# A change to a kernel

A Trainium2 kernel in Tile for eight cores. Each change is traced through the code before it is run; then its result is given, and at the end why.

## The inputs

From the reference program:

~~~python
D_MODEL = 1024
BATCH = 1
SEQ = 2048
DEPTH = 1
HEAD_DIM = 64
N_ATTN_HEADS = 8
N_KV_HEADS = 2
N_GMLP_GROUPS = 8
GMLP_GROUP_DIM = 64
ATTN_WIDTH = N_ATTN_HEADS * HEAD_DIM
KV_WIDTH = N_KV_HEADS * HEAD_DIM
GMLP_WIDTH = N_GMLP_GROUPS * GMLP_GROUP_DIM
MIX_WIDTH = ATTN_WIDTH + GMLP_WIDTH
IN_WIDTH = ATTN_WIDTH + 2 * KV_WIDTH + 2 * GMLP_WIDTH
WINDOW = 128
BLOCK = 128
CHUNK = 128
N_BUCKETS = 32
MAX_DISTANCE = 128
D_FF = -(-8 * D_MODEL // (3 * 256)) * 256
ALPHA = (2 * DEPTH) ** 0.25
BETA = (8 * DEPTH) ** -0.25
LN_EPS = 1e-5
NEG_INF = -1e30
kernel_name = "hymba_gmlp_swa_sink_deepnorm_adaln"
_first_inputs = setup_float32
_narrow_inputs = setup_float32
~~~

The reference program's inputs, by name, type and shape, before any split over the cores:

~~~text
x: bfloat16 [1, 2048, 1024]
c: bfloat16 [1, 1024]
rel_bias: bfloat16 [32, 8]
w_ada: bfloat16 [1, 1024, 6144]
b_ada: bfloat16 [1, 6144]
w_in: bfloat16 [1, 1024, 1792]
b_in: bfloat16 [1, 1792]
attn_sinks: bfloat16 [1, 8]
gmlp_ln_g: bfloat16 [1, 512]
gmlp_ln_b: bfloat16 [1, 512]
gmlp_w_s: bfloat16 [1, 8, 128, 128]
gmlp_b_s: bfloat16 [1, 8, 128]
attn_out_g: bfloat16 [1, 512]
gmlp_out_g: bfloat16 [1, 512]
w_out: bfloat16 [1, 1024, 1024]
ln1_g: bfloat16 [1, 1024]
ln1_b: bfloat16 [1, 1024]
w_gate_up: bfloat16 [1, 1024, 5632]
w_down: bfloat16 [1, 2816, 1024]
ln2_g: bfloat16 [1, 1024]
ln2_b: bfloat16 [1, 1024]
~~~

## The kernel

This version passes the check below.

~~~python
import math
import numpy as np
import ml_dtypes
import concourse.bass as bass
import concourse.tile as tile
from concourse import mybir
BF = mybir.dt.bfloat16
F32 = mybir.dt.float32
ALU = mybir.AluOpType
ACT = mybir.ActivationFunctionType
AX = mybir.AxisListType
D = 1024
KC = 8
FF = 2816
NF = 22
ALPHA = 2.0 ** 0.25
EPS = 1e-5
NEG = -1e30
GROUPS = [list(range(8))]
CORES = ("core_a", "core_b", "hbm")
def input_shard_spec():
    return {"c": (None, CORES), "w_ada": (None, CORES, None)}
def _bucket(n):
    n = np.maximum(np.asarray(n), 0)
    nf = np.maximum(n, 16).astype(np.float32)
    large = 16 + (np.log(nf / np.float32(16)) / math.log(8.0) * 16).astype(np.int32)
    large = np.minimum(large, 31)
    return np.where(n < 16, n, large)
def _consts():
    bf = ml_dtypes.bfloat16
    sq = np.zeros((128, 256), np.float32)
    sq[:, 0:128] = np.eye(128)
    sq[:, 128:256] = np.triu(np.ones((128, 128)))
    small = np.zeros((36, 384 + 512 + 4 + 512), np.float32)
    for k in range(384):
        d = k - 127
        small[_bucket(d) if 0 <= d < 128 else 32, k] = 1.0
    for g in range(8):
        small[g, 384 + g * 64 : 384 + (g + 1) * 64] = 1.0
    for r in range(36):
        small[r, 896 + r % 4] = 1.0
        small[r, 900 + (r % 4) * 128 : 900 + (r % 4 + 1) * 128] = 1.0
    halo = np.zeros((8, 1), np.float32)
    halo[0, 0] = NEG
    return sq.astype(bf), small.astype(bf), halo
def kernel(tc, ins, outs):
    nc = tc.nc
    out = outs[0]
    sq_np, small_np, halo_np = _consts()
    sq_d = nc.inline_tensor(sq_np, name="csq")
    small_d = nc.inline_tensor(small_np, name="csmall")
    halo_d = nc.inline_tensor(halo_np, name="chalo")
    def row(name, lo=0, n=None):
        a = ins[name][0:1, :]
        return a if n is None else a[:, lo : lo + n]
    def dap(name, off, ap):
        return bass.AP(ins[name], off, ap)
    SYNC = mybir.DependencyInfo(mybir.DependencyClass.Sync, mybir.DependencyReason.DATA)
    def after(inst, gate):
        tc.add_manual_dep(inst.ins, gate.ins.name, SYNC, reason="load order")
        return inst
    bulk = []
    def load(dst, src, gate=None, depth=3):
        d = nc.sync.dma_start(out=dst, in_=src)
        if gate is not None:
            after(d, gate)
        elif len(bulk) >= depth:
            after(d, bulk[-depth])
        bulk.append(d)
        return d
    with (
        tc.tile_pool(name="pers", bufs=1) as pp,
        tc.tile_pool(name="wg", bufs=8) as pwg,
        tc.tile_pool(name="wo", bufs=1) as pwo,
        tc.tile_pool(name="zz", bufs=2) as pz,
        tc.tile_pool(name="sm", bufs=2) as psm,
        tc.tile_pool(name="ps", bufs=8, space=bass.MemoryType.PSUM) as pps,
        tc.tile_pool(name="dr", bufs=1, space=bass.MemoryType.DRAM) as pdr,
        tc.manual_schedule(),
    ):
        def bank(dt=F32, n=None, name="bank"):
            return pps.tile([128, n or (512 if dt == F32 else 1024)], dt, name=name, tag="bank")
        early = tc.tile_pool(name="early", bufs=1)
        pe_ = early.__enter__()
        cT = pp.tile([128, 1], BF, name="cT")
        nc.sync.dma_start(out=cT[:], in_=dap("c", 0, [[1, 128], [1, 1]]))
        wadaA = pwg.tile([128, 2048], BF, name="wadaA", tag="wgu")
        nc.sync.dma_start(out=wadaA[:], in_=ins["w_ada"][0, :, 0:2048])
        sq = pp.tile([128, 256], BF, name="sq")
        nc.scalar.dma_start(out=sq[:], in_=sq_d[:, :])
        ident = sq[:, 0:128]
        triu = sq[:, 128:256]
        small = pp.tile([36, 1412], BF, name="small")
        nc.scalar.dma_start(out=small[:], in_=small_d[:, :])
        sc = pp.tile([128, 1], BF, name="sc")
        nc.scalar.activation(sc[:], cT[:], ACT.Silu)
        pid = nc.sync.partition_id()
        own = pid * 256
        prev = ((pid + 7) % 8) * 256 + 128
        x = pp.tile([128, 2, 1024], BF, name="x")
        xh = pe_.tile([128, 1024], BF, name="xh")
        nc.sync.dma_start(out=x[:], in_=ins["x"][0, bass.ds(own, 256), :].rearrange("(b p) d -> p b d", p=128))
        nc.sync.dma_start(out=xh[:], in_=ins["x"][0, bass.ds(prev, 128), :])
        recvA = pp.tile([36, 512], BF, name="recvA")
        recvB = pp.tile([36, 2, 512], BF, name="recvB")
        nc.sync.dma_start(out=recvA[32:36, :], in_=dap("b_ada", 0, [[512, 4], [1, 512]]))
        ws = pwg.tile([128, 8, 128], BF, name="ws", tag="wgu")
        rel = pp.tile([33, 8], BF, name="rel")
        ones = pp.tile([1, 128], BF, name="ones")
        mhalf = pp.tile([128, 8], F32, name="mhalf")
        scr = pp.tile([128, 32], BF, name="scr")
        nc.vector.memset(rel[32:33, :], NEG)
        nc.vector.memset(ones[:], 1.0)
        nc.vector.memset(mhalf[:], -0.5)
        nc.sync.dma_start(out=rel[0:32, :], in_=ins["rel_bias"][:, :])
        brow = pp.tile([1, 1152], BF, name="brow")
        nc.sync.dma_start(out=brow[:], in_=row("b_in", 640, 1152))
        nc.vector.tensor_copy(scr[:], sc[:].to_broadcast([128, 32]))
        def ada_mm(src):
            p = bank(name="ada")
            for j in range(4):
                nc.tensor.matmul(p[32 * j : 32 * j + 32, :], scr[:], src[:, 512 * j : 512 * j + 512],
                                 start=True, stop=True, tile_position=(0, 32 * j))
            return p
        modA = pe_.tile([128, 512], BF, name="modA")
        p = ada_mm(wadaA)
        gateA = nc.vector.tensor_copy(modA[:], p[:])
        with tc.collective(replica_groups=GROUPS, shared_outs=[recvA[0:32, :]], sems=1) as cc:
            (s0,) = cc.sems
            inc = cc.remote_dma_broadcast_einops(recvA[0:32, :], modA[0:128:32, :], remote_sem=s0,
                                                 repeat="R j f -> S (R j) f")
            cc.wait_inc(s0, inc, acquire=[recvA[0:32, :]])
        winv = ins["w_in"][0].rearrange("(k p) n -> p k n", p=128)
        win = pe_.tile([128, KC, 1792], BF, name="win")
        wqr = pwg.tile([128, KC, 512], BF, name="wqr", tag="wgu")
        wadaB = pwg.tile([128, 2, 2048], BF, name="wadaB", tag="wgu")
        wo = pwo.tile([128, KC, 1024], BF, name="wo", tag="wo")
        H0, H1 = slice(0, 4), slice(4, 8)
        load(win[:, H0, 1280:1792], winv[:, H0, 1280:1792], gate=gateA)
        load(win[:, H1, 1280:1792], winv[:, H1, 1280:1792])
        nc.sync.dma_start(out=ws[:], in_=ins["gmlp_w_s"][0].rearrange("g t s -> t g s"))
        load(win[:, H0, 768:1280], winv[:, H0, 768:1280])
        load(win[:, H1, 768:1280], winv[:, H1, 768:1280])
        hT = pe_.tile([128, KC, 384], BF, name="hT")
        for b in (1, 2, 0):
            p = bank(BF, name="xTp")
            src = xh if b == 0 else x[:, b - 1, :]
            for k in range(KC):
                nc.tensor.transpose(p[:, k * 128 : (k + 1) * 128], src[:, k * 128 : (k + 1) * 128], ident)
            dst = hT[:, :, b * 128 : (b + 1) * 128]
            pv3 = p[:].rearrange("p (k t) -> p k t", k=KC)
            if b == 2:
                nc.scalar.activation(dst, pv3, ACT.Copy)
            else:
                nc.vector.tensor_copy(dst, pv3)
        pb = bank(name="pbias")
        nc.tensor.matmul(pb[0:8, 0:384], rel[:], small[0:33, 0:384], start=True, stop=True)
        eb = pp.tile([8, 384], BF, name="eb")
        nc.scalar.activation(eb[:], pb[0:8, 0:384], ACT.Copy)
        edr = pdr.tile([8, 384], BF, name="edr")
        nc.sync.dma_start(out=edr[:], in_=eb[:])
        load(win[:, :, 512:768], winv[:, :, 512:768])
        hmask = pp.tile([128, 1], F32, name="hmask")
        nc.sync.dma_start(out=hmask[:], in_=halo_d[bass.ds(pid, 1), :].to_broadcast([128, 1]))
        sink = pp.tile([128, 8], BF, name="sink")
        nc.sync.dma_start(out=sink[:], in_=dap("attn_sinks", 0, [[0, 128], [1, 8]]))
        bq = pp.tile([128, 5], BF, name="bq")
        nc.sync.dma_start(out=bq[0:64, 0:4], in_=dap("b_in", 0, [[1, 64], [64, 4]]))
        nc.sync.dma_start(out=bq[64:128, 0:4], in_=dap("b_in", 256, [[1, 64], [64, 4]]))
        nc.sync.dma_start(out=bq[:, 4:5], in_=dap("b_in", 512, [[1, 128], [1, 1]]))
        bias = pe_.tile([128, 8, 256], BF, name="bias")
        edr_ap = edr[:]
        nc.sync.dma_start(out=bias[:], in_=bass.AP(edr_ap.tensor, edr_ap.offset, [[1, 128], [384, 8], [1, 256]]))
        lng = pp.tile([128, 2, 512], BF, name="lng")
        nc.sync.dma_start(out=lng[:, 0, :], in_=dap("gmlp_ln_g", 0, [[0, 128], [1, 512]]))
        nc.sync.dma_start(out=lng[:, 1, :], in_=dap("gmlp_ln_b", 0, [[0, 128], [1, 512]]))
        bs = pp.tile([8, 128], BF, name="bs")
        nc.sync.dma_start(out=bs[:], in_=ins["gmlp_b_s"][0])
        wadaBv = ins["w_ada"][0, :, 2048:6144].rearrange("p (s n) -> p s n", s=2)
        load(wadaB[:, 0, :], wadaBv[:, 0, :])
        load(wadaB[:, 1, :], wadaBv[:, 1, :])
        nc.sync.dma_start(out=recvB[32:36, :, :], in_=dap("b_ada", 2048, [[512, 4], [2048, 2], [1, 512]]))
        load(wqr[:, H0, :], winv[:, H0, 0:512])
        load(wqr[:, H1, :], winv[:, H1, 0:512])
        og = pp.tile([128, 8], BF, name="og")
        nc.sync.dma_start(out=og[:, 0:4], in_=dap("attn_out_g", 0, [[1, 128], [128, 4]]))
        nc.sync.dma_start(out=og[:, 4:8], in_=dap("gmlp_out_g", 0, [[1, 128], [128, 4]]))
        wov = ins["w_out"][0].rearrange("(k p) n -> p k n", p=128)
        for k in (4, 6, 0, 2):
            load(wo[:, k : k + 2, :], wov[:, k : k + 2, :])
        l1c = pp.tile([128, 2, 8], BF, name="l1c")
        nc.sync.dma_start(out=l1c[:, 0, :], in_=dap("ln1_g", 0, [[1, 128], [128, 8]]))
        nc.sync.dma_start(out=l1c[:, 1, :], in_=dap("ln1_b", 0, [[1, 128], [128, 8]]))
        wguv = ins["w_gate_up"][0].rearrange("(k p) n -> p k n", p=128)
        wgu = []
        def load_wgu(pool, g, **kw):
            t = pool.tile([128, KC, 512], BF, name=f"wgu{g}", **kw)
            load(t[:, :, 0:256], wguv[:, :, g * 256 : (g + 1) * 256])
            load(t[:, :, 256:512], wguv[:, :, FF + g * 256 : FF + (g + 1) * 256])
            wgu.append(t)
        lnb = {}
        def load_rows(*names):
            for nm in names:
                lnb[nm] = pp.tile([128, 1024], BF, name="bc_" + nm)
                nc.sync.dma_start(out=lnb[nm][:], in_=dap(nm, 0, [[0, 128], [1, 1024]]))
        for g in range(8):
            load_wgu(pwg, g, tag="wgu")
            if g == 3:
                load_rows("ln1_g", "ln1_b")
        load_rows("ln2_g", "ln2_b")
        pm = bank(name="pmA")
        pmv = pm[:, 0:16].rearrange("p (i j) -> p i j", i=4)
        for i in range(4):
            nc.tensor.matmul(pmv[:, i, :], recvA[:, i * 128 : (i + 1) * 128], small[0:36, 896:900], start=True, stop=True)
        mA = pp.tile([128, 16], F32, name="mA")
        pmr = pm[:, 0:16].rearrange("p (i j) -> p j i", i=4)
        mAv = mA[:].rearrange("p (j i) -> p j i", j=4)
        nc.vector.tensor_copy(mAv[:, 0:2, :], pmr[:, 0:2, :])
        nc.vector.tensor_scalar(mAv[:, 2:4, :], pmr[:, 2:4, :], 1.0, None, ALU.add)
        for k in range(KC):
            if k % 3 == 2:
                nc.scalar.activation(hT[:, k, :], hT[:, k, :], ACT.Identity, scale=mA[:, 8 + k : 9 + k], bias=mA[:, k : k + 1])
            else:
                nc.vector.tensor_scalar(hT[:, k, :], hT[:, k, :], mA[:, 8 + k : 9 + k], mA[:, k : k + 1], ALU.mult, ALU.add)
        def rsqrt(dst, src, scale, eps=EPS):
            n = src.shape[-1]
            t = psm.tile([128, 8], F32, name="rs", tag="rs")
            nc.vector.tensor_scalar(t[:, 0:n], src, scale, eps, ALU.mult, ALU.add)
            nc.gpsimd.tensor_tensor(dst, t[:, 0:n], mhalf[:, 0:n], ALU.pow)
        def proj_g(b, what):
            p = bank(name="pg")
            lo = 768 + what * 512
            for k in range(KC):
                nc.tensor.matmul(p[:], hT[:, k, 128 + b * 128 : 256 + b * 128], win[:, k, lo : lo + 512],
                                 start=(k == 0), stop=False)
            nc.tensor.matmul(p[:], ones[:], brow[:, 128 + what * 512 : 640 + what * 512], start=False, stop=True)
            t = pe_.tile([128, 512], BF, name=f"gel{b}{what}")
            nc.scalar.activation(t[:], p[:], ACT.Gelu_apprx_tanh)
            return t
        def g3(t):
            return t[:].rearrange("p (g c) -> p g c", g=8)
        def bc64(t):
            return t[:].unsqueeze(2).to_broadcast([128, 8, 64])
        def gmlp_norm(b, gv):
            gsum = psm.tile([128, 8], F32, name="gsum", tag="gsum")
            nc.vector.tensor_reduce(gsum[:], g3(gv), AX.X, ALU.add)
            mean = psm.tile([128, 8], F32, name="mean", tag="mean")
            nc.vector.tensor_scalar(mean[:], gsum[:], 1.0 / 64, None, ALU.mult)
            vn = pe_.tile([128, 512], BF, name=f"vn{b}")
            nc.vector.tensor_tensor(g3(vn), g3(gv), bc64(mean), ALU.subtract)
            sqv = pe_.tile([128, 512], BF, name=f"sqv{b}", tag="sqv")
            nc.vector.tensor_tensor(sqv[:], vn[:], vn[:], ALU.mult)
            gvar = psm.tile([128, 8], F32, name="gvar", tag="gvar")
            nc.vector.tensor_reduce(gvar[:], g3(sqv), AX.X, ALU.add)
            grs = psm.tile([128, 8], F32, name="grs", tag="grs")
            rsqrt(grs[:], gvar[:], 1.0 / 64)
            return vn, grs
        def gmlp_affine(vn, grs):
            nc.vector.tensor_tensor(g3(vn), g3(vn), bc64(grs), ALU.mult)
            nc.vector.tensor_tensor(vn[:], vn[:], lng[:, 0, :], ALU.mult)
            nc.vector.tensor_tensor(vn[:], vn[:], lng[:, 1, :], ALU.add)
        vb = [proj_g(0, 1), proj_g(1, 1)]
        wsT = pe_.tile([128, 8, 128], BF, name="wsT")
        p = bank(BF, name="wsp")
        for g in range(8):
            nc.tensor.transpose(p[:, g * 128 : (g + 1) * 128], ws[:, g, :], ident)
        nc.vector.tensor_tensor(wsT[:], p[:].rearrange("p (g t) -> p g t", g=8),
                                triu.unsqueeze(1).to_broadcast([128, 8, 128]), ALU.mult)
        ub = [proj_g(0, 0), proj_g(1, 0)]
        vg = [gmlp_norm(b, vb[b]) for b in range(2)]
        modB = pe_.tile([128, 2, 512], BF, name="modB")
        pB = [ada_mm(wadaB[:, s, :]) for s in range(2)]
        for s in range(2):
            nc.scalar.activation(modB[:, s, :], pB[s][:], ACT.Copy)
        with tc.collective(replica_groups=GROUPS, shared_outs=[recvB[0:32]], sems=1) as cc:
            (s0,) = cc.sems
            inc = cc.remote_dma_broadcast_einops(recvB[0:32], modB[0:128:32], remote_sem=s0,
                                                 repeat="R j s f -> S (R j) s f")
            cc.wait_inc(s0, inc, acquire=[recvB[0:32]])
        nsink = pp.tile([128, 8], F32, name="nsink")
        bqf = pp.tile([128, 5], F32, name="bqf")
        ogf = pp.tile([128, 8], F32, name="ogf")
        nc.vector.tensor_copy(bqf[:], bq[:])
        nc.vector.tensor_scalar(nsink[:].rearrange("p (i g u) -> p g i u", g=2, i=2),
                                sink[:].rearrange("p (g i u) -> p g i u", g=2, i=2), -1.0, None, ALU.mult)
        kT = pe_.tile([128, 384], BF, name="kT")
        p = bank(name="pk")
        for k in range(KC):
            nc.tensor.matmul(p[:, 0:384], win[:, k, 512:640], hT[:, k, :], start=(k == 0), stop=(k == KC - 1))
        nc.scalar.activation(kT[:], p[:, 0:384], ACT.Identity, bias=bqf[:, 4:5])
        v = pe_.tile([128, 3, 128], BF, name="v")
        p = bank(name="pv")
        for b in range(3):
            pv_ = p[:, b * 128 : (b + 1) * 128]
            for k in range(KC):
                nc.tensor.matmul(pv_, hT[:, k, b * 128 : (b + 1) * 128], win[:, k, 640:768], start=(k == 0), stop=False)
            nc.tensor.matmul(pv_, ones[:], brow[:, 0:128], start=False, stop=True)
        nc.scalar.activation(v[:], p[:, 0:384].rearrange("p (b c) -> p b c", b=3), ACT.Identity)
        gmlp_affine(*vg[0])
        for kh in range(2):
            for g in range(2):
                ks = slice(kh * 4, kh * 4 + 4)
                nc.vector.tensor_copy(
                    win[:, ks, 0:512].rearrange("p k (i g d) -> p k i g d", i=4, g=2)[:, :, :, g, :],
                    wqr[:, ks, g * 256 : (g + 1) * 256].rearrange("p k (i d) -> p k i d", i=4))
        qT = pe_.tile([128, 4, 256], BF, name="qT")
        def proj_q(i):
            p = bank(name="pq")
            for k in range(KC):
                nc.tensor.matmul(p[:, 0:256], win[:, k, i * 128 : (i + 1) * 128], hT[:, k, 128:384], start=(k == 0), stop=(k == KC - 1))
            nc.vector.tensor_scalar(qT[:, i, :], p[:, 0:256], bqf[:, i : i + 1], 0.125, ALU.add, ALU.mult)
        gbc = pp.tile([128, 2, 1024], BF, name="gbc")
        def gate_rows(w, s, j0):
            for h in range(2):
                p = bank(name="pgb")
                nc.tensor.matmul(p[:], small[0:36, 900 + (j0 + h) * 128 : 1028 + (j0 + h) * 128], recvB[:, s, :],
                                 start=True, stop=True)
                nc.scalar.activation(gbc[:, w, h * 512 : (h + 1) * 512], p[:], ACT.Copy, scale=1.0 / ALPHA)
        def fold(eng, k):
            eng.tensor_tensor(wo[:, k, :], wo[:, k, :], gbc[:, 0, :], ALU.mult)
        def columns2():
            pm = bank(name="pmB")
            pmv = pm[:, 0:32].rearrange("p (s i j) -> p s i j", s=2, i=4)
            for s in range(2):
                for i in range(4):
                    nc.tensor.matmul(pmv[:, s, i, :], recvB[:, s, i * 128 : (i + 1) * 128], small[0:36, 896:900], start=True, stop=True)
            mB = pp.tile([128, 16], F32, name="mB")
            pmr = pm[:, 0:32].rearrange("p (s i j) -> p s j i", s=2, i=4)
            nc.vector.tensor_copy(mB[:, 0:8].rearrange("p (j i) -> p j i", j=2), pmr[:, 0, 2:4, :])
            nc.vector.tensor_scalar(mB[:, 8:16].rearrange("p (j i) -> p j i", j=2), pmr[:, 1, 0:2, :], 1.0, None, ALU.add)
            ab = pp.tile([128, 2, 8], F32, name="ab")
            nc.vector.tensor_tensor(ab[:, 0, :], l1c[:, 0, :], mB[:, 8:16], ALU.mult)
            nc.vector.tensor_tensor(ab[:, 1, :], l1c[:, 1, :], mB[:, 8:16], ALU.mult)
            nc.vector.tensor_tensor(ab[:, 1, :], ab[:, 1, :], mB[:, 0:8], ALU.add)
            return ab
        att = [dict(), dict()]
        def qk(b, i2):
            a = att[b]
            pts = a[i2] = [bank(name="lgA"), bank(name="lgB")]
            for u in range(2):
                i = i2 * 2 + u
                for half in range(2):
                    lo = 64 * half
                    nc.tensor.matmul(pts[half][:, u * 256 : (u + 1) * 256], qT[lo : lo + 64, i, b * 128 : (b + 1) * 128],
                                     kT[lo : lo + 64, b * 128 : b * 128 + 256], start=True, stop=True,
                                     tile_position=(lo, 0))
        def softmax_group(b, i2):
            a = att[b]
            pts = a[i2]
            if i2 == 0:
                for nm in ("rmax", "negm", "den"):
                    a[nm] = psm.tile([128, 8], F32, name=nm, tag=nm)
                a["P"] = pe_.tile([128, 8, 256], BF, name=f"P{b}")
            rmax, negm, den, P = a["rmax"], a["negm"], a["den"], a["P"]
            bt = bias0 if b == 0 else bias
            for half in range(2):
                for u in range(2):
                    h, n = i2 * 2 + u + 4 * half, i2 * 4 + half * 2 + u
                    sl = pts[half][:, u * 256 : (u + 1) * 256]
                    nc.vector.tensor_tensor_reduce(sl, sl, bt[:, h, ::-1], 1.0, NEG, ALU.add, ALU.max, rmax[:, n : n + 1])
            ns = slice(i2 * 4, i2 * 4 + 4)
            nc.vector.scalar_tensor_tensor(negm[:, ns], rmax[:, ns], -1.0, nsink[:, ns], ALU.mult, ALU.min)
            for half in range(2):
                for u in range(2):
                    h, n = i2 * 2 + u + 4 * half, i2 * 4 + half * 2 + u
                    nc.scalar.activation(P[:, h, :], pts[half][:, u * 256 : (u + 1) * 256], ACT.Exp,
                                         bias=negm[:, n : n + 1], accum_out=den[:, n : n + 1])
        def softmax_end(b):
            a = att[b]
            es = psm.tile([128, 8], F32, name="es", tag="es")
            nc.vector.tensor_tensor(es[:], a["negm"][:], nsink[:], ALU.subtract)
            nc.scalar.activation(es[:], es[:], ACT.Exp)
            nc.vector.tensor_tensor(a["den"][:], a["den"][:], es[:], ALU.add)
            a["rinv"] = psm.tile([128, 8], F32, name="rinv", tag="rinv")
            rv = a["rinv"][:].rearrange("p (g i u) -> p g i u", g=2, i=2)
            dv = a["den"][:].rearrange("p (i g u) -> p g i u", g=2, i=2)
            nc.vector.reciprocal(rv, dv)
        ORDER = [0, 1, 4, 5, 2, 3, 6, 7]
        def p_transpose(b, q4):
            a = att[b]
            if q4 == 0:
                a["PT"] = pe_.tile([128, 8, 2, 128], BF, name=f"PT{b}", tag="PT")
            p = bank(BF, name="ptp")
            for n, h in enumerate(ORDER[q4 * 4 : q4 * 4 + 4]):
                for half in range(2):
                    o = (n * 2 + half) * 128
                    nc.tensor.transpose(p[:, o : o + 128], a["P"][:, h, half * 128 : (half + 1) * 128], ident)
            dst = a["PT"][:, q4 * 4 : q4 * 4 + 4].rearrange("p a b c -> p (a b c)")
            if q4 == 0:
                nc.vector.tensor_copy(dst, p[:])
            else:
                nc.scalar.activation(dst, p[:], ACT.Copy)
        def pv(b):
            a = att[b]
            po = bank(name="po")
            for n, h in enumerate(ORDER):
                for half in range(2):
                    nc.tensor.matmul(po[:, h * 64 : (h + 1) * 64], a["PT"][:, n, half, :],
                                     v[:, b + half, (h // 4) * 64 : (h // 4) * 64 + 64], start=(half == 0), stop=(half == 1))
            at = pe_.tile([128, 512], BF, name=f"at{b}", tag="at")
            nc.vector.tensor_tensor(g3(at), po[:].rearrange("p (h d) -> p h d", h=8), bc64(a["rinv"]), ALU.mult)
            return at
        mT = [pe_.tile([128, KC, 128], BF, name=f"mT{b}") for b in range(2)]
        junk = pe_.tile([128, 512], BF, name="junk")
        def rms_of(w, t):
            ssq = psm.tile([128, 1], F32, name="ssq", tag=f"ssq{w}")
            nc.scalar.activation(junk[:], t[:], ACT.Square, accum_out=ssq[:])
            rms = psm.tile([128, 1], F32, name="rms", tag=f"rms{w}")
            rsqrt(rms[:], ssq[:], 1.0 / 512)
            return rms
        def mix_T(b, w, t, rms):
            nc.vector.tensor_scalar(t[:], t[:], rms[:], None, ALU.mult)
            p = bank(BF, name="mtp")
            for k in range(4):
                nc.tensor.transpose(p[:, k * 128 : (k + 1) * 128], t[:, k * 128 : (k + 1) * 128], ident)
            for k in range(4):
                kk = w * 4 + k
                if k % 2:
                    nc.scalar.activation(mT[b][:, kk, :], p[:, k * 128 : (k + 1) * 128], ACT.Copy, scale=ogf[:, kk : kk + 1])
                else:
                    nc.vector.tensor_scalar(mT[b][:, kk, :], p[:, k * 128 : (k + 1) * 128], ogf[:, kk : kk + 1], None, ALU.mult)
        def gmlp_mix(b):
            vn = vg[b][0]
            pg = bank(name="pmix")
            nc.tensor.matmul(pg[:], bs[:], small[0:8, 384:896], start=True, stop=True, skip_group_check=True)
            for g in range(8):
                nc.tensor.matmul(pg[:, g * 64 : (g + 1) * 64], wsT[:, g, :], vn[:, g * 64 : (g + 1) * 64],
                                 start=False, stop=True, skip_group_check=True)
            return pg
        def gate(b, pg):
            gm = pe_.tile([128, 512], BF, name=f"gm{b}", tag="gm")
            nc.vector.tensor_tensor(gm[:], pg[:], ub[b][:], ALU.mult)
            return gm
        h2T = pp.tile([128, KC, 256], BF, name="h2T")
        x1 = x
        def normalize(pz2, dst):
            st = psm.tile([128, 2, 6], F32, name="st", tag="st")
            for h in range(2):
                nc.vector.bn_stats(st[:, h, :], pz2[h][:])
            mv = psm.tile([128, 2], F32, name="mv", tag="mv")
            nc.vector.bn_aggr(mv[:], st[:].rearrange("p a b -> p (a b)"))
            rstd = psm.tile([128, 1], F32, name="rstd", tag="rstd")
            rsqrt(rstd[:], mv[:, 1:2], 1.0, EPS / ALPHA ** 2)
            nmr = psm.tile([128, 1], F32, name="nmr", tag="nmr")
            nc.vector.scalar_tensor_tensor(nmr[:], mv[:, 0:1], -1.0, rstd[:], ALU.mult, ALU.mult)
            nc.scalar.activation(dst[:, 0:512], pz2[0][:], ACT.Identity, scale=rstd[:], bias=nmr[:])
            nc.vector.tensor_scalar(dst[:, 512:1024], pz2[1][:], mv[:, 0:1], rstd[:], ALU.subtract, ALU.mult)
        def outproj(b, ks, pz2, start, stop):
            for h in range(2):
                hs = slice(h * 512, (h + 1) * 512)
                if start:
                    nc.tensor.matmul(pz2[h][:], ident, x[:, b, hs], start=True, stop=False)
                for k in ks:
                    nc.tensor.matmul(pz2[h][:], mT[b][:, k, :], wo[:, k, hs], start=False, stop=stop and k == ks[-1])
        def ln1(b, pz2):
            n1 = pz.tile([128, 1024], BF, name="n1", tag="n1")
            normalize(pz2, n1)
            return n1
        def ln1_T(b, n1):
            p = bank(BF, name="h2p")
            for k in range(KC):
                nc.tensor.transpose(p[:, k * 128 : (k + 1) * 128], n1[:, k * 128 : (k + 1) * 128], ident)
            for k in range(KC):
                dst = h2T[:, k, b * 128 : (b + 1) * 128]
                srcp = p[:, k * 128 : (k + 1) * 128]
                if k % 2:
                    nc.scalar.activation(dst, srcp, ACT.Identity, bias=ab[:, 1, k : k + 1], scale=ab[:, 0, k : k + 1])
                else:
                    nc.vector.tensor_scalar(dst, srcp, ab[:, 0, k : k + 1], ab[:, 1, k : k + 1], ALU.mult, ALU.add)
            nc.gpsimd.tensor_tensor(x1[:, b, :], n1[:], lnb["ln1_g"][:], ALU.mult)
            nc.gpsimd.tensor_tensor(x1[:, b, :], x1[:, b, :], lnb["ln1_b"][:], ALU.add)
        GM, AT = (4, 5, 6, 7), (0, 1, 2, 3)
        proj_q(0)
        bias0 = pe_.tile([128, 8, 256], BF, name="bias0")
        nc.vector.tensor_scalar(bias0[:, :, 128:256], bias[:, :, 128:256], hmask[:], None, ALU.add)
        nc.vector.tensor_copy(bias0[:, :, 0:128], bias[:, :, 0:128])
        proj_q(1)
        gate_rows(0, 0, 0)
        gmlp_affine(*vg[1])
        proj_q(2)
        nc.vector.tensor_copy(ogf[:], og[:])
        fold(nc.gpsimd, 6)
        proj_q(3)
        fold(nc.vector, 4)
        qk(0, 0)
        qk(0, 1)
        pg0 = gmlp_mix(0)
        pg1 = gmlp_mix(1)
        softmax_group(0, 0)
        gm0 = gate(0, pg0)
        rms0 = rms_of(1, gm0)
        fold(nc.gpsimd, 7)
        softmax_group(0, 1)
        mix_T(0, 1, gm0, rms0)
        gm1 = gate(1, pg1)
        rms1 = rms_of(1, gm1)
        fold(nc.gpsimd, 2)
        fold(nc.vector, 5)
        qk(1, 0)
        softmax_end(0)
        softmax_group(1, 0)
        mix_T(1, 1, gm1, rms1)
        z0 = [bank(name=f"z0{h}") for h in range(2)]
        outproj(0, GM, z0, True, False)
        p_transpose(0, 0)
        p_transpose(0, 1)
        qk(1, 1)
        fold(nc.vector, 0)
        at0 = pv(0)
        rmsa0 = rms_of(0, at0)
        fold(nc.gpsimd, 3)
        softmax_group(1, 1)
        z1 = [bank(name=f"z1{h}") for h in range(2)]
        outproj(1, GM, z1, True, False)
        fold(nc.vector, 1)
        mix_T(0, 0, at0, rmsa0)
        softmax_end(1)
        p_transpose(1, 0)
        p_transpose(1, 1)
        outproj(0, AT, z0, False, True)
        at1 = pv(1)
        rmsa1 = rms_of(0, at1)
        gate_rows(1, 1, 2)
        ab = columns2()
        n10 = ln1(0, z0)
        mix_T(1, 0, at1, rmsa1)
        outproj(1, AT, z1, False, True)
        ln1_T(0, n10)
        n11 = ln1(1, z1)
        early.__exit__(None, None, None)
        with tc.tile_pool(name="late", bufs=1, reuse_waits="tile") as pl:
            for g in range(8, 11):
                load_wgu(pl, g)
            wd = pl.tile([128, NF, 1024], BF, name="wd")
            wdv = ins["w_down"][0].rearrange("(f p) n -> p f n", p=128)
            for f in range(0, NF, 2):
                load(wd[:, f : f + 2, :], wdv[:, f : f + 2, :])
            actT = pl.tile([128, NF, 256], BF, name="actT")
            def ffn(f, lo, hi):
                n = hi - lo
                t = wgu[f // 2]
                o = (f % 2) * 128
                p = bank(name="pgu")
                for w in range(2):
                    for k in range(KC):
                        nc.tensor.matmul(p[:, w * n : (w + 1) * n], t[:, k, w * 256 + o : w * 256 + o + 128],
                                         h2T[:, k, lo:hi], start=(k == 0), stop=(k == KC - 1))
                sg = psm.tile([128, 256], BF, name="sg", tag="sg")
                nc.scalar.activation(sg[:, 0:n], p[:, 0:n], ACT.Silu)
                nc.vector.tensor_tensor(actT[:, f, lo:hi], sg[:, 0:n], p[:, n : 2 * n], ALU.mult)
            NB0 = 5
            for f in range(NB0):
                ffn(f, 0, 128)
                if f == 2:
                    ln1_T(1, n11)
            for f in range(NB0):
                ffn(f, 128, 256)
            for f in range(NB0, NF):
                ffn(f, 0, 256)
                if f >= 13:
                    for c in range((f - 13) * 22 // 9, (f - 12) * 22 // 9):
                        nc.vector.tensor_tensor(wd[:, c, :], wd[:, c, :], gbc[:, 1, :], ALU.mult)
            for b in range(2):
                pz2 = [bank(name=f"pd{h}") for h in range(2)]
                for h in range(2):
                    hs = slice(h * 512, (h + 1) * 512)
                    nc.tensor.matmul(pz2[h][:], ident, x1[:, b, hs], start=True, stop=False)
                    for f in range(NF):
                        nc.tensor.matmul(pz2[h][:], actT[:, f, b * 128 : (b + 1) * 128], wd[:, f, hs],
                                         start=False, stop=(f == NF - 1))
                ob = pz.tile([128, 1024], BF, name="ob", tag="n1")
                normalize(pz2, ob)
                nc.vector.tensor_tensor(ob[:], ob[:], lnb["ln2_g"][:], ALU.mult)
                nc.vector.tensor_tensor(ob[:], ob[:], lnb["ln2_b"][:], ALU.add)
                every = pwo.tile([128, 8, 1024], BF, name=f"every{b}", tag="wo")
                with tc.collective(replica_groups=GROUPS, shared_outs=[every[:]], sems=1) as cc:
                    (s0,) = cc.sems
                    inc = cc.remote_dma_broadcast_einops(every[:], ob[:], remote_sem=s0, repeat="R p f -> S p R f")
                    cc.wait_inc(s0, inc, acquire=[every[:]])
                nc.sync.dma_start(out=out[0].rearrange("(r b p) d -> b p r d", r=8, b=2)[b], in_=every[:])
~~~

## The check

Each version is built for the chip and then run in the instruction-level simulator with its race detector on. The run must end, and the outputs must be finite and agree with the reference within bounds. A version can fail by a data race, a semaphore race, a deadlock, NaN or inf, wrong values, a read of memory that it has not written, or a refusal by the build. The simulator fills memory that was never written with NaN and refuses most reads of bytes that still belong to an earlier tile. Tile gives a tile its slot at its first write; tiles of one tag take their slots in the order in which the code first writes them, while other ready work may be reordered; a deadlock over slots is found when the kernel is built.

## Change 1, to the kernel above

~~~diff
--- before.py
+++ after.py
@@ -134,13 +134,12 @@
         win = pe_.tile([128, KC, 1792], BF, name="win")
         wqr = pwg.tile([128, KC, 512], BF, name="wqr", tag="wgu")
         wadaB = pwg.tile([128, 2, 2048], BF, name="wadaB", tag="wgu")
+        wadaBv = ins["w_ada"][0, :, 2048:6144].rearrange("p (s n) -> p s n", s=2)
         wo = pwo.tile([128, KC, 1024], BF, name="wo", tag="wo")
         H0, H1 = slice(0, 4), slice(4, 8)
         load(win[:, H0, 1280:1792], winv[:, H0, 1280:1792], gate=gateA)
         load(win[:, H1, 1280:1792], winv[:, H1, 1280:1792])
-        nc.sync.dma_start(out=ws[:], in_=ins["gmlp_w_s"][0].rearrange("g t s -> t g s"))
-        load(win[:, H0, 768:1280], winv[:, H0, 768:1280])
-        load(win[:, H1, 768:1280], winv[:, H1, 768:1280])
+        load(win[:, :, 512:768], winv[:, :, 512:768])
         hT = pe_.tile([128, KC, 384], BF, name="hT")
         for b in (1, 2, 0):
             p = bank(BF, name="xTp")
@@ -159,32 +158,33 @@
         nc.scalar.activation(eb[:], pb[0:8, 0:384], ACT.Copy)
         edr = pdr.tile([8, 384], BF, name="edr")
         nc.sync.dma_start(out=edr[:], in_=eb[:])
-        load(win[:, :, 512:768], winv[:, :, 512:768])
+        load(win[:, H0, 768:1280], winv[:, H0, 768:1280])
+        load(win[:, H1, 768:1280], winv[:, H1, 768:1280])
+        bq = pp.tile([128, 5], BF, name="bq")
+        nc.sync.dma_start(out=bq[:, 4:5], in_=dap("b_in", 512, [[1, 128], [1, 1]]))
+        load(wadaB[:, 0, :], wadaBv[:, 0, :])
+        load(wadaB[:, 1, :], wadaBv[:, 1, :])
+        lng = pp.tile([128, 2, 512], BF, name="lng")
+        nc.sync.dma_start(out=lng[:, 0, :], in_=dap("gmlp_ln_g", 0, [[0, 128], [1, 512]]))
+        nc.sync.dma_start(out=lng[:, 1, :], in_=dap("gmlp_ln_b", 0, [[0, 128], [1, 512]]))
+        load(wqr[:, H0, :], winv[:, H0, 0:512])
+        load(wqr[:, H1, :], winv[:, H1, 0:512])
+        nc.sync.dma_start(out=ws[:], in_=ins["gmlp_w_s"][0].rearrange("g t s -> t g s"))
+        bs = pp.tile([8, 128], BF, name="bs")
+        nc.sync.dma_start(out=bs[:], in_=ins["gmlp_b_s"][0])
+        nc.sync.dma_start(out=recvB[32:36, :, :], in_=dap("b_ada", 2048, [[512, 4], [2048, 2], [1, 512]]))
+        nc.sync.dma_start(out=bq[0:64, 0:4], in_=dap("b_in", 0, [[1, 64], [64, 4]]))
+        nc.sync.dma_start(out=bq[64:128, 0:4], in_=dap("b_in", 256, [[1, 64], [64, 4]]))
+        og = pp.tile([128, 8], BF, name="og")
+        nc.sync.dma_start(out=og[:, 0:4], in_=dap("attn_out_g", 0, [[1, 128], [128, 4]]))
+        nc.sync.dma_start(out=og[:, 4:8], in_=dap("gmlp_out_g", 0, [[1, 128], [128, 4]]))
         hmask = pp.tile([128, 1], F32, name="hmask")
         nc.sync.dma_start(out=hmask[:], in_=halo_d[bass.ds(pid, 1), :].to_broadcast([128, 1]))
         sink = pp.tile([128, 8], BF, name="sink")
         nc.sync.dma_start(out=sink[:], in_=dap("attn_sinks", 0, [[0, 128], [1, 8]]))
-        bq = pp.tile([128, 5], BF, name="bq")
-        nc.sync.dma_start(out=bq[0:64, 0:4], in_=dap("b_in", 0, [[1, 64], [64, 4]]))
-        nc.sync.dma_start(out=bq[64:128, 0:4], in_=dap("b_in", 256, [[1, 64], [64, 4]]))
-        nc.sync.dma_start(out=bq[:, 4:5], in_=dap("b_in", 512, [[1, 128], [1, 1]]))
         bias = pe_.tile([128, 8, 256], BF, name="bias")
         edr_ap = edr[:]
         nc.sync.dma_start(out=bias[:], in_=bass.AP(edr_ap.tensor, edr_ap.offset, [[1, 128], [384, 8], [1, 256]]))
-        lng = pp.tile([128, 2, 512], BF, name="lng")
-        nc.sync.dma_start(out=lng[:, 0, :], in_=dap("gmlp_ln_g", 0, [[0, 128], [1, 512]]))
-        nc.sync.dma_start(out=lng[:, 1, :], in_=dap("gmlp_ln_b", 0, [[0, 128], [1, 512]]))
-        bs = pp.tile([8, 128], BF, name="bs")
-        nc.sync.dma_start(out=bs[:], in_=ins["gmlp_b_s"][0])
-        wadaBv = ins["w_ada"][0, :, 2048:6144].rearrange("p (s n) -> p s n", s=2)
-        load(wadaB[:, 0, :], wadaBv[:, 0, :])
-        load(wadaB[:, 1, :], wadaBv[:, 1, :])
-        nc.sync.dma_start(out=recvB[32:36, :, :], in_=dap("b_ada", 2048, [[512, 4], [2048, 2], [1, 512]]))
-        load(wqr[:, H0, :], winv[:, H0, 0:512])
-        load(wqr[:, H1, :], winv[:, H1, 0:512])
-        og = pp.tile([128, 8], BF, name="og")
-        nc.sync.dma_start(out=og[:, 0:4], in_=dap("attn_out_g", 0, [[1, 128], [128, 4]]))
-        nc.sync.dma_start(out=og[:, 4:8], in_=dap("gmlp_out_g", 0, [[1, 128], [128, 4]]))
         wov = ins["w_out"][0].rearrange("(k p) n -> p k n", p=128)
         for k in (4, 6, 0, 2):
             load(wo[:, k : k + 2, :], wov[:, k : k + 2, :])
@@ -260,12 +260,21 @@
             nc.vector.tensor_tensor(vn[:], vn[:], lng[:, 0, :], ALU.mult)
             nc.vector.tensor_tensor(vn[:], vn[:], lng[:, 1, :], ALU.add)
         vb = [proj_g(0, 1), proj_g(1, 1)]
-        wsT = pe_.tile([128, 8, 128], BF, name="wsT")
-        p = bank(BF, name="wsp")
-        for g in range(8):
-            nc.tensor.transpose(p[:, g * 128 : (g + 1) * 128], ws[:, g, :], ident)
-        nc.vector.tensor_tensor(wsT[:], p[:].rearrange("p (g t) -> p g t", g=8),
-                                triu.unsqueeze(1).to_broadcast([128, 8, 128]), ALU.mult)
+        bkf = pp.tile([128, 1], F32, name="bkf")
+        nc.vector.tensor_copy(bkf[:], bq[:, 4:5])
+        kT = pe_.tile([128, 384], BF, name="kT")
+        p = bank(name="pk")
+        for k in range(KC):
+            nc.tensor.matmul(p[:, 0:384], win[:, k, 512:640], hT[:, k, :], start=(k == 0), stop=(k == KC - 1))
+        nc.scalar.activation(kT[:], p[:, 0:384], ACT.Identity, bias=bkf[:])
+        v = pe_.tile([128, 3, 128], BF, name="v")
+        p = bank(name="pv")
+        for b in range(3):
+            pv_ = p[:, b * 128 : (b + 1) * 128]
+            for k in range(KC):
+                nc.tensor.matmul(pv_, hT[:, k, b * 128 : (b + 1) * 128], win[:, k, 640:768], start=(k == 0), stop=False)
+            nc.tensor.matmul(pv_, ones[:], brow[:, 0:128], start=False, stop=True)
+        nc.scalar.activation(v[:], p[:, 0:384].rearrange("p (b c) -> p b c", b=3), ACT.Identity)
         ub = [proj_g(0, 0), proj_g(1, 0)]
         vg = [gmlp_norm(b, vb[b]) for b in range(2)]
         modB = pe_.tile([128, 2, 512], BF, name="modB")
@@ -277,38 +286,30 @@
             inc = cc.remote_dma_broadcast_einops(recvB[0:32], modB[0:128:32], remote_sem=s0,
                                                  repeat="R j s f -> S (R j) s f")
             cc.wait_inc(s0, inc, acquire=[recvB[0:32]])
-        nsink = pp.tile([128, 8], F32, name="nsink")
-        bqf = pp.tile([128, 5], F32, name="bqf")
-        ogf = pp.tile([128, 8], F32, name="ogf")
-        nc.vector.tensor_copy(bqf[:], bq[:])
-        nc.vector.tensor_scalar(nsink[:].rearrange("p (i g u) -> p g i u", g=2, i=2),
-                                sink[:].rearrange("p (g i u) -> p g i u", g=2, i=2), -1.0, None, ALU.mult)
-        kT = pe_.tile([128, 384], BF, name="kT")
-        p = bank(name="pk")
-        for k in range(KC):
-            nc.tensor.matmul(p[:, 0:384], win[:, k, 512:640], hT[:, k, :], start=(k == 0), stop=(k == KC - 1))
-        nc.scalar.activation(kT[:], p[:, 0:384], ACT.Identity, bias=bqf[:, 4:5])
-        v = pe_.tile([128, 3, 128], BF, name="v")
-        p = bank(name="pv")
-        for b in range(3):
-            pv_ = p[:, b * 128 : (b + 1) * 128]
-            for k in range(KC):
-                nc.tensor.matmul(pv_, hT[:, k, b * 128 : (b + 1) * 128], win[:, k, 640:768], start=(k == 0), stop=False)
-            nc.tensor.matmul(pv_, ones[:], brow[:, 0:128], start=False, stop=True)
-        nc.scalar.activation(v[:], p[:, 0:384].rearrange("p (b c) -> p b c", b=3), ACT.Identity)
         gmlp_affine(*vg[0])
+        gmlp_affine(*vg[1])
+        wsT = pe_.tile([128, 8, 128], BF, name="wsT")
+        p = bank(BF, name="wsp")
+        for g in range(8):
+            nc.tensor.transpose(p[:, g * 128 : (g + 1) * 128], ws[:, g, :], ident)
+        nc.vector.tensor_tensor(wsT[:], p[:].rearrange("p (g t) -> p g t", g=8),
+                                triu.unsqueeze(1).to_broadcast([128, 8, 128]), ALU.mult)
         for kh in range(2):
             for g in range(2):
                 ks = slice(kh * 4, kh * 4 + 4)
                 nc.vector.tensor_copy(
                     win[:, ks, 0:512].rearrange("p k (i g d) -> p k i g d", i=4, g=2)[:, :, :, g, :],
                     wqr[:, ks, g * 256 : (g + 1) * 256].rearrange("p k (i d) -> p k i d", i=4))
+        nsink = pp.tile([128, 8], F32, name="nsink")
+        bqf = pp.tile([128, 4], F32, name="bqf")
+        ogf = pp.tile([128, 8], F32, name="ogf")
+        nc.vector.tensor_scalar(bqf[:], bq[:, 0:4], 0.125, None, ALU.mult)
         qT = pe_.tile([128, 4, 256], BF, name="qT")
         def proj_q(i):
             p = bank(name="pq")
             for k in range(KC):
                 nc.tensor.matmul(p[:, 0:256], win[:, k, i * 128 : (i + 1) * 128], hT[:, k, 128:384], start=(k == 0), stop=(k == KC - 1))
-            nc.vector.tensor_scalar(qT[:, i, :], p[:, 0:256], bqf[:, i : i + 1], 0.125, ALU.add, ALU.mult)
+            nc.scalar.activation(qT[:, i, :], p[:, 0:256], ACT.Identity, bias=bqf[:, i : i + 1], scale=0.125)
         gbc = pp.tile([128, 2, 1024], BF, name="gbc")
         def gate_rows(w, s, j0):
             for h in range(2):
@@ -344,27 +345,30 @@
                     nc.tensor.matmul(pts[half][:, u * 256 : (u + 1) * 256], qT[lo : lo + 64, i, b * 128 : (b + 1) * 128],
                                      kT[lo : lo + 64, b * 128 : b * 128 + 256], start=True, stop=True,
                                      tile_position=(lo, 0))
-        def softmax_group(b, i2):
+        def row_max(b, i2):
             a = att[b]
             pts = a[i2]
             if i2 == 0:
                 for nm in ("rmax", "negm", "den"):
                     a[nm] = psm.tile([128, 8], F32, name=nm, tag=nm)
                 a["P"] = pe_.tile([128, 8, 256], BF, name=f"P{b}")
-            rmax, negm, den, P = a["rmax"], a["negm"], a["den"], a["P"]
+            rmax, negm = a["rmax"], a["negm"]
             bt = bias0 if b == 0 else bias
-            for half in range(2):
-                for u in range(2):
+            for u in range(2):
+                for half in range(2):
                     h, n = i2 * 2 + u + 4 * half, i2 * 4 + half * 2 + u
                     sl = pts[half][:, u * 256 : (u + 1) * 256]
                     nc.vector.tensor_tensor_reduce(sl, sl, bt[:, h, ::-1], 1.0, NEG, ALU.add, ALU.max, rmax[:, n : n + 1])
             ns = slice(i2 * 4, i2 * 4 + 4)
             nc.vector.scalar_tensor_tensor(negm[:, ns], rmax[:, ns], -1.0, nsink[:, ns], ALU.mult, ALU.min)
+        def exps(b, i2):
+            a = att[b]
+            pts = a[i2]
             for half in range(2):
                 for u in range(2):
                     h, n = i2 * 2 + u + 4 * half, i2 * 4 + half * 2 + u
-                    nc.scalar.activation(P[:, h, :], pts[half][:, u * 256 : (u + 1) * 256], ACT.Exp,
-                                         bias=negm[:, n : n + 1], accum_out=den[:, n : n + 1])
+                    nc.scalar.activation(a["P"][:, h, :], pts[half][:, u * 256 : (u + 1) * 256], ACT.Exp,
+                                         bias=a["negm"][:, n : n + 1], accum_out=a["den"][:, n : n + 1])
         def softmax_end(b):
             a = att[b]
             es = psm.tile([128, 8], F32, name="es", tag="es")
@@ -376,7 +380,7 @@
             dv = a["den"][:].rearrange("p (i g u) -> p g i u", g=2, i=2)
             nc.vector.reciprocal(rv, dv)
         ORDER = [0, 1, 4, 5, 2, 3, 6, 7]
-        def p_transpose(b, q4):
+        def p_transpose(b, q4, eng):
             a = att[b]
             if q4 == 0:
                 a["PT"] = pe_.tile([128, 8, 2, 128], BF, name=f"PT{b}", tag="PT")
@@ -386,7 +390,7 @@
                     o = (n * 2 + half) * 128
                     nc.tensor.transpose(p[:, o : o + 128], a["P"][:, h, half * 128 : (half + 1) * 128], ident)
             dst = a["PT"][:, q4 * 4 : q4 * 4 + 4].rearrange("p a b c -> p (a b c)")
-            if q4 == 0:
+            if eng is nc.vector:
                 nc.vector.tensor_copy(dst, p[:])
             else:
                 nc.scalar.activation(dst, p[:], ACT.Copy)
@@ -402,9 +406,11 @@
             return at
         mT = [pe_.tile([128, KC, 128], BF, name=f"mT{b}") for b in range(2)]
         junk = pe_.tile([128, 512], BF, name="junk")
-        def rms_of(w, t):
+        def square(w, t):
             ssq = psm.tile([128, 1], F32, name="ssq", tag=f"ssq{w}")
             nc.scalar.activation(junk[:], t[:], ACT.Square, accum_out=ssq[:])
+            return ssq
+        def rms_of(w, ssq):
             rms = psm.tile([128, 1], F32, name="rms", tag=f"rms{w}")
             rsqrt(rms[:], ssq[:], 1.0 / 512)
             return rms
@@ -470,60 +476,65 @@
             nc.gpsimd.tensor_tensor(x1[:, b, :], n1[:], lnb["ln1_g"][:], ALU.mult)
             nc.gpsimd.tensor_tensor(x1[:, b, :], x1[:, b, :], lnb["ln1_b"][:], ALU.add)
         GM, AT = (4, 5, 6, 7), (0, 1, 2, 3)
+        bias0 = pe_.tile([128, 8, 256], BF, name="bias0")
+        nc.gpsimd.tensor_scalar(bias0[:, :, 128:256], bias[:, :, 128:256], hmask[:], None, ALU.add)
+        nc.gpsimd.tensor_copy(bias0[:, :, 0:128], bias[:, :, 0:128])
         proj_q(0)
-        bias0 = pe_.tile([128, 8, 256], BF, name="bias0")
-        nc.vector.tensor_scalar(bias0[:, :, 128:256], bias[:, :, 128:256], hmask[:], None, ALU.add)
-        nc.vector.tensor_copy(bias0[:, :, 0:128], bias[:, :, 0:128])
+        gm = [gate(b, gmlp_mix(b)) for b in range(2)]
+        sqs = [square(1, gm[0]), square(1, gm[1])]
         proj_q(1)
         gate_rows(0, 0, 0)
-        gmlp_affine(*vg[1])
+        nc.vector.tensor_copy(ogf[:], og[:])
+        nc.vector.tensor_scalar(nsink[:].rearrange("p (i g u) -> p g i u", g=2, i=2),
+                                sink[:].rearrange("p (g i u) -> p g i u", g=2, i=2), -1.0, None, ALU.mult)
+        rms0 = rms_of(1, sqs[0])
+        rms1 = rms_of(1, sqs[1])
         proj_q(2)
-        nc.vector.tensor_copy(ogf[:], og[:])
-        fold(nc.gpsimd, 6)
+        fold(nc.gpsimd, 4)
+        fold(nc.gpsimd, 5)
+        mix_T(0, 1, gm[0], rms0)
         proj_q(3)
-        fold(nc.vector, 4)
+        fold(nc.vector, 6)
         qk(0, 0)
         qk(0, 1)
-        pg0 = gmlp_mix(0)
-        pg1 = gmlp_mix(1)
-        softmax_group(0, 0)
-        gm0 = gate(0, pg0)
-        rms0 = rms_of(1, gm0)
-        fold(nc.gpsimd, 7)
-        softmax_group(0, 1)
-        mix_T(0, 1, gm0, rms0)
-        gm1 = gate(1, pg1)
-        rms1 = rms_of(1, gm1)
-        fold(nc.gpsimd, 2)
-        fold(nc.vector, 5)
+        mix_T(1, 1, gm[1], rms1)
+        fold(nc.vector, 7)
+        row_max(0, 0)
+        exps(0, 0)
+        row_max(0, 1)
+        exps(0, 1)
         qk(1, 0)
-        softmax_end(0)
-        softmax_group(1, 0)
-        mix_T(1, 1, gm1, rms1)
         z0 = [bank(name=f"z0{h}") for h in range(2)]
         outproj(0, GM, z0, True, False)
-        p_transpose(0, 0)
-        p_transpose(0, 1)
+        row_max(1, 0)
+        softmax_end(0)
         qk(1, 1)
-        fold(nc.vector, 0)
-        at0 = pv(0)
-        rmsa0 = rms_of(0, at0)
-        fold(nc.gpsimd, 3)
-        softmax_group(1, 1)
+        exps(1, 0)
+        fold(nc.gpsimd, 0)
+        fold(nc.gpsimd, 1)
         z1 = [bank(name=f"z1{h}") for h in range(2)]
         outproj(1, GM, z1, True, False)
-        fold(nc.vector, 1)
+        p_transpose(0, 0, nc.vector)
+        p_transpose(0, 1, nc.scalar)
+        row_max(1, 1)
+        exps(1, 1)
+        at0 = pv(0)
+        sqa0 = square(0, at0)
+        rmsa0 = rms_of(0, sqa0)
+        fold(nc.vector, 2)
+        fold(nc.vector, 3)
+        softmax_end(1)
+        p_transpose(1, 0, nc.vector)
+        p_transpose(1, 1, nc.scalar)
         mix_T(0, 0, at0, rmsa0)
-        softmax_end(1)
-        p_transpose(1, 0)
-        p_transpose(1, 1)
+        at1 = pv(1)
+        sqa1 = square(0, at1)
+        rmsa1 = rms_of(0, sqa1)
         outproj(0, AT, z0, False, True)
-        at1 = pv(1)
-        rmsa1 = rms_of(0, at1)
         gate_rows(1, 1, 2)
         ab = columns2()
+        mix_T(1, 0, at1, rmsa1)
         n10 = ln1(0, z0)
-        mix_T(1, 0, at1, rmsa1)
         outproj(1, AT, z1, False, True)
         ln1_T(0, n10)
         n11 = ln1(1, z1)
~~~

### Trace

1. Hunks in order.
- Loads: `wadaBv` is defined earlier. `win[:, :, 512:768]` moves ahead, and the 768:1280 halves move after the `edr` store. `wadaB`, `wqr` and `ws` (tag "wgu", 8 slots) are now first written in that order. `bq`, `lng`, `bs`, `og`, `recvB[32:36]`, `hmask`, `sink` and `bias` loads are permuted.
- After `vb`: the `wsT` block leaves; `bkf` [128,1], `kT` and `v` come in (banks "pk", "pv").
- After the second collective: `nsink`/`bqf`/`kT`/`v` leave; both `gmlp_affine` calls and the `wsT` block sit here; `bqf` becomes [128,4] scaled by 0.125; `proj_q` evacuates on ScalarE.
- `softmax_group` splits into `row_max` and `exps`.
- `p_transpose` takes `eng`.
- `rms_of` splits into `square` and `rms_of`.
- Main sequence: `bias0` moves to GpSimd, both gates are formed in one list, and folds, transposes and out-projections are permuted.

2. Loads: who writes before each read? `bkf` copies `bq[:, 4:5]`, whose DMA `dap("b_in", 512, ...)` comes before it. `bqf` reads `bq[:, 0:4]`, written by two DMAs covering partitions 0-63 and 64-127. `lng`, `bs`, `og`, `sink` and `hmask` are all loaded before their readers in code. `load` gates each bulk DMA on `bulk[-3]`, an earlier entry, so those edges point backwards only.

3. Tag "wgu": first writes are now `wadaA`, `wadaB`, `wqr`, `ws`, `wgu0`..`wgu3`, filling 8 slots. `wgu4`..`wgu7` need the first four released. Their last readers are `ada_mm(wadaA)`, `ada_mm(wadaB[...])`, the `tensor_copy` from `wqr`, and the `ws` transposes. Does any of those need a DMA queued behind `wgu4`? Their inputs, including `lng`, `recvB` and the `win` pieces, are all queued earlier on sync. Later in that queue come only `wgu` halves and the `ln2` rows. No circle there.

4. `kT` and `v`: the matmuls read `win[:, k, 512:640]` and `640:768`, both covered by the moved load 512:768, and `hT` after modulation. The bias operand `bkf[:]` is [128,1] F32 in SBUF. Bank "pv" holds three groups in disjoint columns 0, 128 and 256, each run to completion before the next start. The Trainium skill says `first_mm` clears bits and not data, so the finished columns keep their sums.

5. `proj_q`: old value (p + b)·0.125; new value 0.125·p + `bqf`, with `bqf` = 0.125·b. Equal. The ScalarE reads PSUM and writes SBUF, which the engine may do. `ogf` is written by `nc.vector.tensor_copy(ogf[:], og[:])` before the first `mix_T`; `nsink` is written before `row_max(0, 0)`.

6. `bias0` on GpSimd: inputs `bias` and `hmask` and the output are SBUF tiles, so the ban on PSUM for that engine is not touched. The two instructions write columns 128:256 and 0:128, so neither reads the other.

7. `row_max`/`exps`: `a["P"]`, `negm` and `den` are created in `row_max(b, 0)` and used by `exps` later. Column index n for i2=0 is half*2+u, giving 0..3; for i2=1 it is 4..7; `ns` covers the same columns. `softmax_end(0)` follows `exps(0, 1)`, and `softmax_end(1)` follows `exps(1, 1)`.

8. PSUM banks, live count in code order: `qk(0, 0)` and `qk(0, 1)` hold 4, the `mtp` bank of `mix_T(1, 1, ...)` makes 5. Both `exps(0, ·)` return 4. `qk(1, 0)` 2, `z0` 4, `qk(1, 1)` 6, `exps(1, 0)` back to 4, `z1` 6, one "ptp" 7. After `exps(1, 1)` 4, plus "po" 5. The peak stays at or below 8, and each release belongs to earlier code.

9. Single-slot tags in pool `early` (`bufs=1`): "sqv", "PT", "at" and "gm". "PT": `PT0` is last read in `pv(0)`, and `PT1` is first written in `p_transpose(1, 0, nc.vector)` after it. "at": `at0` is last read in `mix_T(0, 0, at0, rmsa0)`, which precedes `at1 = pv(1)`. "sqv": each is reduced before the next is written.

10. Now "gm". Does the second gate overlap the life of the first? The function is unchanged: `gm = pe_.tile([128, 512], BF, name=f"gm{b}", tag="gm")`, with `pe_` from `tc.tile_pool(name="early", bufs=1)`. One slot serves `gm0` and `gm1`. The old code wrote `gm0 = gate(0, pg0)`, then `mix_T(0, 1, gm0, rms0)`, then `gm1 = gate(1, pg1)`.
The new line is `gm = [gate(b, gmlp_mix(b)) for b in range(2)]`.
Trip b=0: pmix bank, VectorE writes `gm0`, which takes the only slot.
Trip b=1: second pmix bank, VectorE `tensor_tensor` is the first write of `gm1` and needs that slot.

11. When is `gm0` released? Its accessors are `square(1, gm[0])` on ScalarE, then in `mix_T(0, 1, gm[0], rms0)` the VectorE `tensor_scalar(t[:], t[:], rms[:], ...)` and four TensorE transposes from `t`. All of these come after the `gm1` write in code. The scaling in `mix_T` is a VectorE instruction behind the blocked `gm1` write in the same queue; the Trainium skill's page on PSUM calls VectorE's queue strict FIFO. So `gm1`'s write waits for `gm0`'s release, and the release waits for an instruction queued behind that write.

12. Could reordering lift the VectorE scaling in front? The kernel runs under `tc.manual_schedule()`, whose exact effect is not printed. Setting queue order aside, `mix_T(0, 1)` needs only `rms0`, `gm0` and `ogf`, so a free reordering would not be barred by data. The code order, however, places it after `proj_q(1)`, `gate_rows`, `ogf`, `nsink` and both `rms_of` calls, and `rms1` needs `sqs[1]`, which reads `gm1`. Its `rsqrt` multiply-add on VectorE also precedes `mix_T(0, 1)`. In the written order the circle is closed.

13. Remaining places. `ssq1` and `rms1` tags in `psm` have 2 slots for two live tiles each. `fold` of `wo` 4..7 precedes `outproj(0, GM, ...)`; folds 0..3 precede `outproj(0, AT, ...)`. `gbc[:, 0, :]` is written by `gate_rows(0, 0, 0)` before the first fold. `junk` is only written, in ScalarE order. Nothing further fails.

14. Weighing: the only fault is the one-slot "gm" tag with both tiles alive at once. It does not depend on timing in the written order, and slot cycles are found while the kernel is built, before any value exists. The forecast is a deadlock over the "gm" slot, with a small remainder for a scheduler that moves the first `mix_T` scaling ahead.

Verdict before the run: it deadlocks (chance of passing: 4 in 100).

### Result

The version deadlocked.

~~~text
concourse.bass_interp.DeadlockException: Deadlock detected!
Tile gm1_489 (needed by I-490, InstTensorTensor from kernel.py::438) is waiting for a slot of tag 'gm' of pool 'early' (bufs=1); all of that tag's slots are held by gm0_477.
If the tiles on a line above must be live at the same time, raise bufs= for their tag or give some of them another tag.
Core 0, ins I-494, InstActivation from kernel.py::411 deadlocked waiting for instruction I-490, InstTensorTensor from kernel.py::438 to complete in instruction I-494
Core 0, ins I-504, InstActivation from kernel.py::312 deadlocked waiting for instruction I-494, InstActivation from kernel.py::411 to start in instruction I-504
Core 0, ins I-507, InstActivation from kernel.py::319 deadlocked waiting for instruction I-504, InstActivation from kernel.py::312 to start in instruction I-507
Core 0, ins I-510, InstActivation from kernel.py::319 deadlocked waiting for instruction I-507, InstActivation from kernel.py::319 to start in instruction I-510
Core 0, ins I-511, InstTensorCopy from kernel.py::487 deadlocked waiting for instruction I-490, InstTensorTensor from kernel.py::438 to start in instruction I-511
Core 0, ins I-512, InstTensorScalarPtr from kernel.py::488 deadlocked waiting for instruction I-511, InstTensorCopy from kernel.py::487 to start in instruction I-512
Core 0, ins I-515, InstTensorScalarPtr from kernel.py::228 deadlocked waiting for instruction I-512, InstTensorScalarPtr from kernel.py::488 to start in instruction I-515
Core 0, ins I-516, InstTensorTensor from kernel.py::229 deadlocked waiting for instruction I-515, InstTensorScalarPtr from kernel.py::228 to complete in instruction I-516
Core 0, ins I-519, InstTensorScalarPtr from kernel.py::228 deadlocked waiting for instruction I-494, InstActivation from kernel.py::411 to complete in instruction I-519
Core 0, ins I-519, InstTensorScalarPtr from kernel.py::228 de
~~~

## Trying a fix

Steps 10 and 11 found it: `gm1_489`, first written by I-490, waits for the one slot of 'gm' in 'early', held by `gm0_477`, whose last readers in `mix_T(0, 1, gm[0], rms0)` come later. Both gates must be live, so each needs its own tag. The message is cut after I-519.

~~~diff
--- before.py
+++ after.py
@@ -435,5 +435,5 @@
             return pg
         def gate(b, pg):
-            gm = pe_.tile([128, 512], BF, name=f"gm{b}", tag="gm")
+            gm = pe_.tile([128, 512], BF, name=f"gm{b}", tag=f"gm{b}")
             nc.vector.tensor_tensor(gm[:], pg[:], ub[b][:], ALU.mult)
             return gm
~~~

With one slot per gate, the write of `gm1` waits for no reader of `gm0`. The cost is 1 KiB per partition in `early`, making it about 79.5 KiB against 79 KiB for `late`; with roughly 119 KiB elsewhere the peak stays under 208 KiB. Tags "at" and "PT" still have sequential lives, and PSUM stays within 8 banks. The main risk left is a fault in the reordered tail that the build never reached. Chance of passing: 90 in 100.

The patched version passed the check.

The pass confirms that a slot per gate cures the fault, and that the tail the failing build never reached holds with it. The patch adds no order and keeps the whole change; it gives up 1 KiB per partition of `early`. "Both gates must be live" holds only for the order that change 1 writes. "Each needs its own tag" is too strict: as the message says, raising `bufs=` for the shared tag is the other way to give each gate a slot. No other printed tag needs mending. The patched version was not run on a chip.

## Why change 1 failed

The deciding rule is that a tile gets its slot at its first write and a tag has `bufs` slots, here one. It comes from the text under "The check", the code's `bufs=1` and the message. Before the change the order of the lines protected the tag: `mix_T(0, 1, gm0, rms0)` stood before `gm1 = gate(1, pg1)`, so the last reader of `gm0` preceded the first write of `gm1`.

On a chip. The build stops while the instructions are being ordered, so no program exists and nothing reaches a chip.

The trace in hindsight. Steps 10 and 11 decided it, and they hold.
Step 2, "gates each bulk DMA on `bulk[-3]`", is false: the first load is gated on `gateA` and the next two on nothing.
Step 3, "only `wgu` halves and the `ln2` rows", is false: eleven `wd` loads and two output stores follow on sync. Its "all queued earlier on sync" is false as well: `ident` is loaded by `nc.scalar.dma_start`.
Step 12, "needs only `rms0`, `gm0` and `ogf`", omits `ident`. That step left open whether the scheduler would move the scaling ahead; I-511 waiting for I-490 to start shows that VectorE kept code order there. The patched version's pass supports the closures of the other slot and bank questions.

To carry over. When a change batches calls that used to alternate with their consumers, check each tag they allocate. With `bufs=N`, a tile's first write waits for the release of an earlier tile once N tiles of that tag hold the slots, so no use that this release needs may itself wait for that write. In straight code, where the engines keep code order, placing every use of the tile N places earlier before the new tile's first write is enough.
